# A change to a kernel

A Trainium2 kernel in Tile. Each change is traced through the code before it is run; then its result is given, and at the end why.

## The inputs

From the reference program:

~~~python
D_MODEL = 1024
BATCH = 1
SEQ = 512
DEPTH = 1
MEM_LEN = 256
CONV_W = D_MODEL
CONV_K = 3
SB_HEADS = 8
SB_HEAD_DIM = 128
SB_W = SB_HEADS * SB_HEAD_DIM
Q_BLOCK = 128
X_HEADS = 4
X_HEAD_DIM = D_MODEL // X_HEADS
D_FF = 2816
RMS_EPS = 1e-6
PROJ_SIZES = (CONV_W, CONV_W, CONV_W, SB_W, SB_W, SB_W, D_MODEL, D_MODEL)
kernel_name = 'hybrid_conv_stickbreak_macaron_layer'
_drawn_inputs = setup_inputs
def setup_inputs(seed: int = 0) -> dict:
    key = jax.random.key(seed)
    ks = jax.random.split(key, 21)
    f32 = jnp.float32
    def dense(k, shape):
        return jax.random.normal(k, shape, f32) * (shape[0] ** -0.5)
    def gain(k):
        return 1.0 + 0.01 * jax.random.normal(k, (D_MODEL,), f32)
    return {
        'x': jax.random.normal(ks[0], (BATCH, SEQ, D_MODEL), f32),
        'mem': jax.random.normal(ks[1], (BATCH, MEM_LEN, D_MODEL), f32),
        'g_ffn1': gain(ks[2]),
        'w_ffn1_gu': dense(ks[3], (D_MODEL, 2 * D_FF)),
        'w_ffn1_down': dense(ks[4], (D_FF, D_MODEL)),
        'g_mix': gain(ks[5]),
        'w_in': dense(ks[6], (D_MODEL, sum(PROJ_SIZES))),
        'b_gate': 0.01 * jax.random.normal(ks[7], (2 * D_MODEL,), f32),
        'conv_w': jax.random.normal(ks[8], (CONV_K, CONV_W), f32) * (CONV_K ** -0.5),
        'w_conv_out': dense(ks[9], (CONV_W, D_MODEL)),
        'w_attn_out': dense(ks[10], (SB_W, D_MODEL)),
        'w_o': dense(ks[11], (D_MODEL, D_MODEL)),
        'g_cross': gain(ks[12]),
        'g_mem': gain(ks[13]),
        'w_cq': dense(ks[14], (D_MODEL, D_MODEL)),
        'w_ckv': dense(ks[15], (D_MODEL, 2 * D_MODEL)),
        'w_co': dense(ks[16], (D_MODEL, D_MODEL)),
        'g_ffn2': gain(ks[17]),
        'w_ffn2_gu': dense(ks[18], (D_MODEL, 2 * D_FF)),
        'w_ffn2_down': dense(ks[19], (D_FF, D_MODEL)),
        'g_final': gain(ks[20]),
    }
def setup_inputs(seed=0):
    import zlib
    import numpy as np
    out = dict(_drawn_inputs(seed))
    spreads = {}
    factors = {'g_ffn1': 8.0,
     'g_mix': 6.147,
     'b_gate': 33.378,
     'g_cross': 64.0,
     'g_mem': 64.0,
     'g_ffn2': 64.0,
     'g_final': 34.837}
    for name, (base, spread) in spreads.items():
        noise = np.random.default_rng([zlib.crc32(name.encode()), seed]).standard_normal(out[name].shape)
        drawn = base * np.exp(spread * noise) if base else spread * noise
        out[name] = __import__('jax').numpy.asarray(drawn.astype(out[name].dtype))
    for name, factor in factors.items():
        out[name] = (out[name] * factor).astype(out[name].dtype)
    return out
~~~

## The kernel

This version passes the check below. Parts that the changes do not touch are left out, as marked.

~~~python
from contextlib import ExitStack, contextmanager
import concourse.bass as bass
import concourse.tile as tile
from concourse import mybir
from concourse._compat import with_exitstack
from concourse.masks import make_identity
F32 = mybir.dt.float32
F32R = mybir.dt.float32r
I32 = mybir.dt.int32
AF = mybir.ActivationFunctionType
ALU = mybir.AluOpType
AX = mybir.AxisListType
P = 128
S = 512
D = 1024
KC = D // P
M = 256
FF = 2816
FC = FF // P
HEADS = 8
XH = 4
EPS = 1e-6
G_FFN1, G_MIX, G_CROSS, G_MEM, G_FFN2 = (8 * i for i in range(5))
B_GC, B_GS = 40, 48
CW = 56
NCONST = 80
# ... lines 27 to 39 left out
WIDE = 1408
AHEAD = 2
UNITS_AHEAD, LOADS_AHEAD = 4, 5
@with_exitstack
def layer_kernel(ctx, tc, xt, xr, memt, consts, g_final, w_gu1, w_dn1, w_dt1, w_qk, w_v, w_cx, w_cb, w_gate,
                 w_mix, w_o, w_ck, w_cv, w_cq, w_co, w_gu2, w_dn2, w_dt2, out):
    nc = tc.nc
    cpool = ctx.enter_context(tc.tile_pool(name="cpool", bufs=1))
# ... lines 48 to 54 stand in the diff
            for name, n in bufs.items():
                pools[name] = s.enter_context(tc.tile_pool(name=nm(name), bufs=n, reuse_waits="tile"))
            yield
    names = {}
# ... lines 59 to 66 stand in the diff
        return psum.tile(list(shape), F32, tag="ps", name=nm("ps"))
    def zbank():
        return psum.tile([P, S], F32, tag="ps", name=nm("z"))
    cst = cpool.tile([P, NCONST], F32, name="cst")
    def col(base, i):
        return cst[:, base + i:base + i + 1]
    ident = cpool.tile([P, P], F32, name="ident")
    ones = cpool.tile([P, P], F32, name="ones")
    nc.gpsimd.memset(ones, 1.0)
# ... lines 76 to 78 left out
    for _ in range(8):
        nc.tensor.matmul(warm[:, :P], ones, ones, start=True, stop=True)
    make_identity(nc, ident)
    def mul(out_, a, b):
        nc.vector.tensor_tensor(out=out_, in0=a, in1=b, op=ALU.mult)
    def split_hi(hi, src, scale=None):
        if scale is None:
            nc.scalar.activation(hi, src, AF.Copy)
        else:
            nc.scalar.activation(hi, src, AF.Copy, scale=scale)
    def split_lo(lo, src, hi, scale=None):
        if scale is None:
            nc.vector.tensor_tensor(out=lo, in0=src, in1=hi.bitcast(F32), op=ALU.subtract)
# ... lines 92 to 100 stand in the diff
    def split_narrow(src, scale=None):
        t = act_tile(F32R)
        hi, lo = t[:, :M], t[:, M:]
        split_hi(hi, src, scale)
        split_lo(lo, src, hi, scale)
        return hi, lo
    def split_some(src, c):
        hi = act_tile(F32R)
        lo = act_tile(F32R)
# ... lines 110 to 112 left out
    def mm3(ps, wh, wl, xh, xl, first, last, **kw):
        nc.tensor.matmul(ps, wh, xh, start=first, stop=False, **kw)
        nc.tensor.matmul(ps, wh, xl, start=False, stop=False, **kw)
        nc.tensor.matmul(ps, wl, xh, start=False, stop=last, **kw)
    prog = []
    def step(fn, block=None, half=0, width=P):
        prog.append((fn, block, half, width))
    def run():
        order = [n for n, s in enumerate(prog) if s[1] is not None]
        blocks = []
        for n in order:
            if not any(b is prog[n][1] for b in blocks):
                blocks.append(prog[n][1])
# ... lines 126 to 146 stand in the diff
            while ready < min(want, len(order)):
                prepare(order[ready])
                ready += 1
            if block is None:
                fn()
            else:
                fn(*parts.pop(n))
                used += 1
        prog.clear()
    held = []
    def evacuate(fn):
        if held:
            held.append(fn)
        else:
            fn()
# ... lines 162 to 166 left out
        for fn in fns:
            fn()
    def tile_step(block, half, xs, evac, n=S, k0=0, ktot=KC, box=None):
        box = {} if box is None else box
        def fn(hi, lo):
            nk = hi.shape[1]
            if k0 == 0:
                box["ps"] = bank((P, n))
            ps = box["ps"]
            for k in range(nk):
                mm3(ps, hi[:, k, :], lo[:, k, :], *xs[k0 + k], k0 + k == 0, k0 + k == ktot - 1)
            if k0 + nk == ktot:
                evacuate(lambda: evac(ps))
        step(fn, block, half)
    def rows_steps(blocks, xs, ntok, evac):
        ps = {}
        for q in range(4):
            def fn(hi, lo, q=q):
                for t in range(ntok):
                    if q == 0:
                        ps[t] = bank()
                    c = slice(t * P, (t + 1) * P)
                    for k in range(2):
                        kk = 2 * q + k
                        xh, xl = xs[kk]
                        nc.tensor.matmul(ps[t], xh[:, c], hi[:, k, :], start=kk == 0, stop=False)
                        nc.tensor.matmul(ps[t], xh[:, c], lo[:, k, :], start=False, stop=False)
                        nc.tensor.matmul(ps[t], xl[:, c], hi[:, k, :], start=False, stop=kk == KC - 1)
                    if q == 3:
# ... lines 196 to 205 stand in the diff
            sq = self.square(h)
            if self.acc is None:
                self.acc = sq
            else:
                nc.vector.tensor_tensor(out=self.acc, in0=self.acc, in1=sq, op=ALU.add)
        def reduce(self, last=None):
            nt = self.n // P
            ps = zbank()
            parts = [self.acc] if last is None else [self.acc, last]
            for part in parts:
                for t in range(nt):
                    nc.tensor.matmul(ps[:, t:t + 1], part[:, t * P:(t + 1) * P], ones[:, 0:1],
                                     start=part is self.acc and t == 0, stop=part is parts[-1],
                                     skip_group_check=True)
            self.newton(ps[:, :nt])
        def newton(self, sums):
            nt = self.n // P
            v = spool.tile([P, nt], F32, tag="nv", name=nm("nv"))
            nc.vector.tensor_scalar(out=v, in0=sums, scalar1=1.0 / D, scalar2=EPS, op0=ALU.mult, op1=ALU.add)
            yi = spool.tile([P, nt], I32, tag="nyi", name=nm("nyi"))
            nc.vector.tensor_scalar(out=yi, in0=v.bitcast(I32), scalar1=1, scalar2=None,
                                    op0=ALU.logical_shift_right)
            y0 = spool.tile([P, nt], I32, tag="ny0", name=nm("ny0"))
            nc.vector.tensor_scalar(out=y0, in0=yi, scalar1=-1.0, scalar2=float(0x5F3759DF),
                                    op0=ALU.mult, op1=ALU.add)
            y = y0.bitcast(F32)
            for _ in range(3):
                a = spool.tile([P, nt], F32, tag="na", name=nm("na"))
                nc.vector.scalar_tensor_tensor(out=a, in0=y, scalar=-0.5, in1=y, op0=ALU.mult, op1=ALU.mult)
                b = spool.tile([P, nt], F32, tag="nb", name=nm("nb"))
                nc.vector.tensor_tensor(out=b, in0=a, in1=v, op=ALU.mult)
                y2 = spool.tile([P, nt], F32, tag="ny", name=nm("ny"), bufs=8)
                nc.vector.scalar_tensor_tensor(out=y2, in0=b, scalar=1.5, in1=y, op0=ALU.add, op1=ALU.mult)
                y = y2
            self.cols = y
        def diagonal(self):
            self.dg = act_tile(F32R), act_tile(F32R)
            for t in range(self.n // P):
                hi, lo = (d[:, t * P:(t + 1) * P] for d in self.dg)
# ... lines 245 to 261 left out
    class Unit:
        def __init__(self, fn, need=-1):
            self.fn, self.need, self.parts = fn, need, None
    class Plan:
        def __init__(self):
            self.steps, self.units, self.loads, self.loaded = [], [], [], 0
        def step(self, fn):
            self.steps.append((fn, None))
# ... lines 270 to 275 left out
        def start_loads(self, upto):
            while self.loaded < min(upto, len(self.loads)):
                self.loads[self.loaded]()
                self.loaded += 1
        def run(self):
            made = 0
            place = {id(u): n for n, u in enumerate(self.units)}
            for fn, last in self.steps:
                if last is not None:
                    while made < min(place[id(last)] + 1 + UNITS_AHEAD, len(self.units)):
                        x = self.units[made]
                        self.start_loads(x.need + 1 + LOADS_AHEAD)
                        x.parts = x.fn()
                        made += 1
# ... lines 290 to 302 stand in the diff
        EARLY = {1: ("x1", 1), 2: ("x2", None), 5: ("x1", "x3", "x1"), 3: ("x3", 1), 6: ("x1", "x1", "x2"),
                 7: ("x3", None), 4: ("x2", None)}
        LATE = {**EARLY, 2: ("x2", "x2", "x1"), 6: ("x1", None), 4: ("x1", None)}
        DMA_ONLY = {**EARLY, 5: ("x1", 2), 6: ("x1", 3), 4: ("x1", None)}
        def unit(self, i, u):
            tiles = [x for x in self.chain[i] if isinstance(x, str)]
            return self.plan.unit(lambda: self.make(i, u), max(self.at[x, u] for x in tiles))
# ... lines 310 to 317 stand in the diff
            if len(then) == 2:
                src, dst = (self.t[k, u] for k in then)
                nc.vector.tensor_tensor(out=dst, in0=dst, in1=src, op=ALU.add)
            elif then[0] is not None:
                nc.gpsimd.dma_start(out=x, in_=self.src[u][then[0]], accum_op=ALU.add)
            return [(hi[:, j:j + self.n], lo[:, j:j + self.n]) for j in range(0, m, self.n)]
    def mm_strassen(ps, sides, units, first, last, **kw):
        parts = [x for u in units for x in u.parts]
        for k, ((ah, al), (bh, bl)) in enumerate(zip(sides, parts)):
# ... lines 327 to 372 stand in the diff
            def evac(i, t, ps):
                t2 = t + 2
                plus, minus = ([c[:, x:x + 1] for x in range(4)] for c in (r.cols, negr))
                if i == 1:
                    copy(("g", t), ps, plus[t])
# ... lines 378 to 384 left out
                elif i == 6:
                    fused(a["u", t], ps, minus[t])
                    mul(a["g", t], a["g", t], a.pop(("u", t)))
                elif i == 7:
                    fused(a["u", t2], ps, minus[t2])
                elif i == 4:
                    copy(("g", t2), ps, plus[t2], AF.Silu)
# ... lines 392 to 398 stand in the diff
                    nc.tensor.transpose(out=ps[:, n * P:(n + 1) * P], in_=a["g", t][:, chunk * P:(chunk + 1) * P],
                                        identity=ident)
                nc.scalar.activation(e[:, 2 * c:2 * c + 2, :].rearrange("p k c -> p (k c)"), ps, AF.Copy)
            nc.vector.tensor_tensor(out=e[:, 4:7:2, :], in0=e[:, 1:4:2, :],
                                    in1=e[:, 0:1, :].to_broadcast([P, 2, 256]), op=ALU.subtract)
            nc.vector.tensor_tensor(out=e[:, 5, :], in0=e[:, 6, :], in1=e[:, 1, :], op=ALU.add)
            nc.vector.tensor_tensor(out=e[:, 7, :], in0=e[:, 5, :], in1=e[:, 2, :], op=ALU.subtract)
            nc.gpsimd.dma_start(out=spilled[:, :, place, :], in_=e[:, 1:, :])
        place, late, row = 0, None, 0
        for b, (_, n) in enumerate(BLOCKS):
# ... lines 409 to 415 stand in the diff
                    w.load(x, u)
# ... lines 417 to 424 stand in the diff
                if opens:
                    banks[name] = bank((P, n))
                ps = banks[name]
                sides = [tuple(x[:, k * 256 + t * P:k * 256 + (t + 1) * P] for x in parts[i]) for k in range(4)]
                mm_strassen(ps, sides, us, opens, True, skip_group_check=not opens)
                evac(i, t, ps)
            for p, i in enumerate(UP):
                if p in turns:
                    plan.step(turns[p])
                if b == 0:
                    plan.unit(lambda i=i: make_side(i), -1)
                us = [w.unit(i, u) for u in range(units)]
                for t in range(2):
                    plan.steps.append((lambda i=i, us=us, t=t, banks=banks, n=n, evac=evac:
                                       product(i, us, t, banks, n, evac), us[-1]))
            m = n // P // 2
            late = [lambda a=a, j=j, m=m, p=place + j: turn(a, j, m, p) for j in range(m)]
            place += m
        for job in late:
# ... lines 444 to 456 stand in the diff
                box["raw"] = side_tile(F32)[:, :m * 256]
                nc.sync.dma_start(out=box["raw"], in_=spilled[:, SIDE.index(i), a:a + m, :].rearrange("p n c -> p (n c)"))
            def make():
                sign = -1.0 if i == 6 else None
                hi, lo = (side_tile(F32R)[:, :m * 256] for _ in range(2))
                split_hi(hi, box["raw"], sign)
                split_lo(lo, box["raw"], hi, sign)
                return hi, lo
            return plan.unit(make, plan.load(load))
        def evac(i, t, ps):
# ... lines 467 to 474 stand in the diff
            if opens and a == 0:
                banks[name] = bank()
            ps = banks[name]
            sides = [tuple(x[:, k * 256 + t * P:k * 256 + (t + 1) * P] for x in sd.parts) for k in range(m)]
            mm_strassen(ps, sides, us, opens and a == 0, a + m == n, skip_group_check=not opens)
            if a + m == n:
                evac(i, t, ps)
        cuts = list(range(0, n, 4))
# ... lines 483 to 489 stand in the diff
            us = []
            for u in range(a // 2, (a + m + 1) // 2):
                for x, first in (("x1", 1), ("x3", 5), ("x2", 2)):
                    if i == first:
                        w.load(x, u)
# ... lines 495 to 548 stand in the diff
    negones = pools["c"].tile([P, P], F32R, name="negones")
    negtri = pools["c"].tile([P, P], F32R, name="negtri")
    nc.vector.tensor_scalar(out=ones_r, in0=ones, scalar1=1.0, scalar2=None, op0=ALU.mult)
    def late_constants():
# ... lines 553 to 565 left out
    def ev_q(hd, ps):
# ... lines 567 to 570 left out
    def ev_k(hd, ps):
# ... lines 572 to 574 left out
    qk_blocks = [w_qk[hd] for hd in range(HEADS)]
    def q_step(hd):
        tile_step(qk_blocks[hd], 0, xm, lambda ps: ev_q(hd, ps))
    def k_step(hd):
        tile_step(qk_blocks[hd], 1, xm, lambda ps: ev_k(hd, ps))
# ... lines 580 to 602 left out
        nc.scalar.activation(t, t, AF.Exp, scale=-1.0)
# ... lines 604 to 610 left out
        hi, lo = wide_tile(F32R), wide_tile(F32R)
# ... lines 612 to 623 left out
        t, sp, after = sps.pop(hd)
# ... lines 625 to 677 left out
    def ev_gate(m, j, ps, sig=True):
        t = act_tile()
        mul(t, ps, rm.row)
# ... lines 681 to 683 left out
    def sigmoid(m, j):
        nc.scalar.activation(gates[m, j], gates[m, j], AF.Sigmoid, bias=col((B_GC, B_GS)[j], m))
    gate_blocks = [w_gate[m] for m in range(KC)]
    def gate_step(m, j, sig=True):
# ... lines 688 to 695 stand in the diff
    values(0)
    cb_blocks = [w_cb[i] for i in range(KC // 2)]
    for hd in range(HEADS):
        late = hd < LATE
        step(lambda hd=hd: scores(hd))
        if hd < HEADS - 1:
            q_step(hd + 1)
            k_step(hd + 1)
# ... lines 704 to 707 left out
        tile_step(cx, 0, xm, ev_cc)
        step(lambda hd=hd: sticks(hd))
        tile_step(cx, 1, xm, lambda ps, hd=hd: ev_cx(hd, ps))
        tile_step(cb_blocks[hd // 2], hd % 2, xm, lambda ps, late=late: ev_cb(late, ps))
        step(lambda hd=hd, late=late: gather(hd, late))
        if hd == 3:
            values(1)
    step(lambda: (sigmoid(0, 0), sigmoid(0, 1)))
    def split_late(i):
        for lst in (ys, yc):
            lst[i] = split(lst[i])
    for m in range(1, KC):
        gate_step(m, 0)
        gate_step(m, 1)
        if m - 1 < LATE:
            step(lambda i=m - 1: split_late(i))
    mg = []
    def ev_conv_out(m, ps):
        mul(gates[m, 0], gates[m, 0], ps)
    def ev_attn_out(m, ps):
        g, f = gates.pop((m, 1)), gates.pop((m, 0))
        mul(g, g, ps)
        nc.vector.tensor_tensor(out=f, in0=f, in1=g, op=ALU.add)
        mg.append(split(f))
    for m in range(KC):
        block = w_mix[m]
        tile_step(block, 0, yc, lambda ps, m=m: ev_conv_out(m, ps))
        tile_step(block, 1, ys, lambda ps, m=m: ev_attn_out(m, ps))
# ... lines 736 to 753 stand in the diff
            tile_step(block, j, mg, lambda ps, m=2 * i + j: after_mixer(m, ps))
            if i == 0 and j == 0:
                step(load_mem)
            if i == 1 and j == 0:
                step(split_mem)
            if i == 3 and j == 0:
                step(rmem.reduce)
    step(hold)
# ... lines 762 to 772 left out
    for u in range(XH):
        block = w_ck[u]
# ... lines 775 to 787 left out
    def softmax(hd):
        for two in range(2):
# ... lines 790 to 807 left out
            for i in range(2):
                half = e[:, i * M:(i + 1) * M]
                nc.vector.tensor_scalar(out=half, in0=half, scalar1=rec[:, i:i + 1], scalar2=None, op0=ALU.mult)
                es[hd, 2 * two + i] = half
    def turn(hd):
        pt = [bank(), bank()]
        for t in range(4):
            for mc in range(2):
                nc.tensor.transpose(out=pt[mc][:, t * P:(t + 1) * P], in_=es[hd, t][:, mc * P:(mc + 1) * P],
                                    identity=ident)
# ... lines 818 to 838 left out
    step(lambda: mix(0))
    step(lambda: turn(1))
    step(lambda: softmax(2))
    cq_steps(3)
    step(lambda: mix(1))
    step(lambda: turn(2))
    step(lambda: softmax(3))
    cross_values(1)
# ... lines 847 to 853 stand in the diff
    for i in range(KC // 2):
        block = w_co[i]
# ... lines 856 to 904 stand in the diff
    return np.ascontiguousarray(
        w.reshape(k // P, P, n // 256, 2, P).transpose(2, 1, 3, 0, 4).reshape(n // 256, P, -1))
def _paired(a, b):
    import numpy as np
    k, n = a.shape
    both = np.stack([w.reshape(k // P, P, n // P, P).transpose(2, 1, 0, 3) for w in (a, b)], axis=2)
    return np.ascontiguousarray(both.reshape(n // P, P, -1))
# ... lines 912 to 914 left out
    for ks, (n, m) in ((k1, n1), (k1, n2), (k2, n2), (k2, n1)):
# ... lines 916 to 931 left out
def kernel(**inputs):
# ... lines 933 to 936 left out
    cb, cc, cx, q, k, v, gc, gs = (i["w_in"][:, D * n:D * (n + 1)] for n in range(8))
    def chan(a):
        return a.reshape(-1, P).T
    consts = np.concatenate(
        [chan(i[n]) for n in ("g_ffn1", "g_mix", "g_cross", "g_mem", "g_ffn2", "b_gate")]
        + [chan(i["conv_w"])], axis=1)
    dn1, dt1 = _down(i["w_ffn1_down"])
# ... lines 944 to 950 stand in the diff
        "w_gu1": _up(i["w_ffn1_gu"]),
        "w_dn1": dn1,
        "w_dt1": dt1,
        "w_qk": _paired(q, k),
# ... lines 955 to 970 left out
    for name, a in arrays.items():
        a = np.ascontiguousarray(a)
        feed[f"in_{name}"] = a
        args.append(nc.dram_tensor(f"in_{name}", a.shape, mybir.dt.from_np(a.dtype), kind="ExternalInput").ap())
    args.append(nc.dram_tensor("out_t", (S // P, P, D), F32, kind="ExternalOutput").ap())
# ... lines 976 to 979 left out
~~~

## The check

Each version is built for the chip and then run in the instruction-level simulator with its race detector on. The run must end, and the outputs must be finite and agree with the reference within bounds. A version can fail by a data race, a semaphore race, a deadlock, NaN or inf, wrong values, a read of memory that it has not written, or a refusal by the build. The simulator fills memory that was never written with NaN and refuses most reads of bytes that still belong to an earlier tile. Tile gives a tile its slot at its first write; tiles of one tag take their slots in the order in which the code first writes them, while other ready work may be reordered; a deadlock over slots is found when the kernel is built. The race detector takes semaphore waits and drains, with what follows from them, as order. Queue order serves between TensorE's matmuls and transposes, except in the row-tile case below; on another engine it does not order a compute instruction's write after an earlier compute instruction's read, whatever the distance. It also counts as data races, when nothing orders them, two engines on one PSUM bank and 32-partition quadrant, reads included; two matmuls from different row tiles of one tiling mode into one bank and quadrant; and two Pool instructions in which different Q7 cores both read or both write the same 16 partitions, the cores being counted from each operand's start partition. A wait on an engine's compute instruction covers its earlier compute instructions. Most reads of SBUF or PSUM bytes last written under another tensor's name are refused, padding included.

## Change 1, to the kernel above

~~~diff
--- before.py
+++ after.py
@@ -48,7 +48,13 @@
     spool = ctx.enter_context(tc.tile_pool(name="spool", bufs=4))
     psum = ctx.enter_context(tc.tile_pool(name="psum", bufs=8, space=bass.MemoryType.PSUM))
     dram = ctx.enter_context(tc.tile_pool(name="dram", bufs=1, space=bass.MemoryType.DRAM))
+    kept = ctx.enter_context(tc.tile_pool(name="kept", bufs=1))
+    KEPT = dict(x1=((P, 1024), 4), whi=((P, 1024), 3), wlo=((P, 1024), 3), E=((P, 4, S), 2), A=((P, S), 8),
+                first=((P, 1024), 2))
     pools = {}
+    def kept_tile(tag, dt=F32):
+        shape, n = KEPT[tag]
+        return kept.tile(list(shape), dt, tag=tag, name=nm(tag), bufs=n)
     @contextmanager
     def phase(**bufs):
         with ExitStack() as s:
@@ -59,8 +65,14 @@
     def nm(base):
         names[base] = names.get(base, 0) + 1
         return f"{base}{names[base]}"
-    def act_tile(dt=F32, shape=(P, S)):
-        return pools["a"].tile(list(shape), dt, tag="A", name=nm("a"))
+    def act_tile(dt=F32):
+        return pools["a"].tile([P, S], dt, tag="a", name=nm("a"))
+    def front():
+        out = [(kept_tile("A", F32R), kept_tile("A", F32R)) for _ in range(4)]
+        for _ in range(2):
+            t = kept_tile("E", F32R)
+            out += [(t[:, 0, :], t[:, 1, :]), (t[:, 2, :], t[:, 3, :])]
+        return out
     def wide_tile(dt=F32):
         return pools["a"].tile([P, WIDE], dt, tag="Z", name=nm("w"), bufs=3)
     def bank(shape=(P, S)):
@@ -92,9 +104,8 @@
         else:
             nc.vector.scalar_tensor_tensor(out=lo, in0=src, scalar=scale, in1=hi.bitcast(F32),
                                            op0=ALU.mult, op1=ALU.subtract)
-    def split(src, scale=None):
-        hi = act_tile(F32R)
-        lo = act_tile(F32R)
+    def split(src, scale=None, room=None):
+        hi, lo = room or (act_tile(F32R), act_tile(F32R))
         split_hi(hi, src, scale)
         split_lo(lo, src, hi, scale)
         return hi, lo
@@ -126,21 +137,21 @@
         raws, parts = [], {}
         def load():
             block = blocks[len(raws)]
-            raw = pools["w"].tile([P, 2048], F32, tag="raw", name=nm("raw"), bufs=2)
-            nc.sync.dma_start(out=raw[:, :block.shape[-1]], in_=block)
-            raws.append(raw)
+            raws.append([])
+            for half in range(2):
+                raw = kept_tile("x1")
+                nc.sync.dma_start(out=raw, in_=block[:, half * 1024:(half + 1) * 1024])
+                raws[-1].append(raw)
         def prepare(n):
             _, block, half, width = prog[n]
             at = next(i for i, b in enumerate(blocks) if b is block)
             while len(raws) < min(at + 2, len(blocks)):
                 load()
-            m = block.shape[-1] // 2
-            hi = pools["w"].tile([P, 1024], F32R, tag="whi", name=nm("whi"))
-            lo = pools["w"].tile([P, 1024], F32R, tag="wlo", name=nm("wlo"))
-            src = raws[at][:, half * m:(half + 1) * m]
-            split_hi(hi[:, :m], src)
-            split_lo(lo[:, :m], src, hi[:, :m])
-            parts[n] = tuple(t[:, :m].rearrange("p (k c) -> p k c", c=width) for t in (hi, lo))
+            hi, lo = kept_tile("whi", F32R), kept_tile("wlo", F32R)
+            src = raws[at][half]
+            split_hi(hi, src)
+            split_lo(lo, src, hi)
+            parts[n] = tuple(t.rearrange("p (k c) -> p k c", c=width) for t in (hi, lo))
         ready = used = 0
         for n, (fn, block, _, _) in enumerate(prog):
             want = 0 if n == 0 else used + 1 if block is None else used + 1 + AHEAD
@@ -196,10 +207,10 @@
                         evacuate(lambda t=t: evac(t, ps[t]))
             step(fn, blocks[q // 2], q % 2, 512)
     class Norm:
-        def __init__(self, n=S):
-            self.n, self.acc = n, None
+        def __init__(self, n=S, room=act_tile):
+            self.n, self.acc, self.room = n, None, room
         def square(self, h):
-            sq = act_tile()[:, :self.n]
+            sq = self.room()[:, :self.n]
             nc.scalar.activation(sq, h, AF.Square)
             return sq
         def add(self, h):
@@ -290,13 +301,12 @@
                 fn()
     class Weights:
         STARTS = {"x1": 0, "x2": 3, "x3": 2}
-        def __init__(self, plan, tiles, n, chain):
-            self.plan, self.src, self.n, self.t, self.at, self.chain = plan, tiles, n, {}, {}, chain
+        def __init__(self, plan, tiles, n, chain, tags):
+            self.plan, self.src, self.n, self.t, self.at, self.chain, self.tags = plan, tiles, n, {}, {}, chain, tags
             self.size = [q[0].shape[-1] for q in tiles]
         def load(self, x, u):
             def fn():
-                tag = x if u < 4 or x == "x2" else x + "b"
-                t = pools["w"].tile([P, 1024], F32, tag=tag, name=nm(x), bufs=xbufs[tag])[:, :self.size[u]]
+                t = weight_tile(self.tags[x] + ("b" if u >= 4 and x != "x2" else ""))[:, :self.size[u]]
                 nc.sync.dma_start(out=t, in_=self.src[u][self.STARTS[x]])
                 self.t[x, u] = t
             self.at[x, u] = self.plan.load(fn)
@@ -310,8 +320,8 @@
         def make(self, i, u):
             x, *then = self.chain[i]
             x = self.t[x, u]
-            hi, lo = (pools["w"].tile([P, 1024], F32R, tag=tag, name=nm(tag), bufs=xbufs["w"])
-                      for tag in ("whi", "wlo"))
+            parity["n"] += 1
+            hi, lo = (weight_tile(tag + ("" if parity["n"] % 5 < 3 else "b"), F32R) for tag in ("whi", "wlo"))
             m = self.size[u]
             split_hi(hi[:, :m], x)
             split_lo(lo[:, :m], x, hi[:, :m])
@@ -327,46 +337,61 @@
             nc.tensor.matmul(ps, ah, bh, start=first and k == 0, stop=False, **kw)
             nc.tensor.matmul(ps, ah, bl, start=False, stop=False, **kw)
             nc.tensor.matmul(ps, al, bh, start=False, stop=last and k == len(parts) - 1, **kw)
-    xbufs = dict(x1=4, x1b=2, x2=3, x3=4, x3b=2, w=5)
-    def up(g, r, w_gu, begin, norm):
+    xbufs = dict(x1b=2, x2=3, x3=4, x3b=2, whib=2, wlob=2)
+    parity = {"n": 0}
+    def weight_tile(tag, dt=F32):
+        if tag in KEPT:
+            return kept_tile(tag, dt)
+        return pools["w"].tile([P, 1024], dt, tag=tag, name=nm(tag), bufs=xbufs[tag])
+    def side_tile(dt=F32R):
+        return pools["s"].tile([P, 1024], dt, tag="side", name=nm("s"))
+    def up(g, r, w_gu, begin, source, norm):
         plan, parts = Plan(), {}
         spilled = dram.tile([P, 7, len(PAIRS), 256], F32, name=nm("spilled"))
         negr = spool.tile([P, 4], F32, tag="negr", name=nm("negr"))
         def half(t):
             return t.rearrange("p (k c) -> p k c", c=256)
         box = {}
-        def prepare():
-            x = [pools["e"].tile([P, 4, S], F32, tag="E", name=nm("x")) for _ in range(2)]
+        def operands():
+            x = box["x"] = [kept_tile("E") for _ in range(2)]
             box["a11"], box["a21"], box["a12"], box["a22"] = (x[k][:, :, s:s + 256] for k in range(2) for s in (0, 256))
-            for k in range(KC):
-                nc.scalar.activation(x[k // 4][:, k % 4, :], h[k], AF.Copy, scale=col(g, k))
-                if k == 3:
-                    make_side(1)
+            return x
+        def scale(ks):
+            for k in ks:
+                x = box["x"][k // 4][:, k % 4, :]
+                nc.scalar.activation(x, source[k] if source else x, AF.Copy, scale=col(g, k))
         def make_side(i):
-            if i in parts:
+            a11, a21, a12, a22 = (box[k] for k in ("a11", "a21", "a12", "a22"))
+            hi, lo = (kept_tile("first", F32R), kept_tile("first", F32R)) if i == 1 else (side_tile(), side_tile())
+            parts[i] = hi, lo
+            if i in (1, 2):
+                for k in range(4):
+                    x = source[4 * (i - 1) + k][:, :256] if source else box["x"][i - 1][:, k, :256]
+                    c, gain = slice(k * 256, (k + 1) * 256), col(g, 4 * (i - 1) + k)
+                    split_hi(hi[:, c], x, gain)
+                    split_lo(lo[:, c], x, hi[:, c], gain)
+                if i == 2:
+                    scale(range(KC))
                 return
-            a11, a21, a12, a22 = (box[k] for k in ("a11", "a21", "a12", "a22"))
             def sum_(out, a, b, op):
                 nc.gpsimd.tensor_tensor(out=out, in0=a, in1=b, op=op)
             if i == 5:
-                box["v"] = half(pools["w"].tile([P, 1024], F32, tag="wlo", name=nm("v"), bufs=xbufs["w"]))
+                box["v"] = half(weight_tile("wlob"))
                 sum_(box["v"], a22, a21, ALU.subtract)
                 sum_(a21, a11, a21, ALU.subtract)
                 sum_(a11, box["v"], a11, ALU.add)
                 sum_(a12, a11, a12, ALU.subtract)
-            src = {1: a11, 2: a12, 5: box.get("v"), 3: a12, 6: a11, 7: a21, 4: a22}[i]
+            src = {5: box.get("v"), 3: a12, 6: a11, 7: a21, 4: a22}[i]
             sign = -1.0 if i == 6 else None
-            hi, lo = (pools["s"].tile([P, 1024], F32R, tag="side", name=nm("s")) for _ in range(2))
             split_hi(half(hi), src, sign)
             split_lo(half(lo), src, half(hi), sign)
-            parts[i] = hi, lo
-            if i == 2:
+            if i == 5:
                 norm()
                 nc.vector.tensor_scalar(out=negr, in0=r.cols, scalar1=-1.0, scalar2=None, op0=ALU.mult)
         def evac_of(n):
             a = {}
             def copy(key, ps, scale, func=AF.Copy):
-                a[key] = act_tile()[:, :n]
+                a[key] = kept_tile("A")[:, :n]
                 nc.scalar.activation(a[key], ps, func, scale=scale)
             def fused(out, ps, scale):
                 nc.vector.scalar_tensor_tensor(out=out, in0=ps, scalar=scale, in1=out, op0=ALU.mult, op1=ALU.add)
@@ -392,7 +417,7 @@
                     mul(a["g", t2], a["g", t2], a.pop(("u", t2)))
             return a, evac
         def turn(a, j, m, place):
-            e = pools["e"].tile([P, 8, 256], F32, tag="E", name=nm("e"))
+            e = kept_tile("E").rearrange("p k (a c) -> p (k a) c", c=256)
             for c, (chunk, order) in enumerate(((j, (2, 3, 0, 1)), (j + m, (0, 1, 2, 3)))):
                 ps = bank()
                 for n, t in enumerate(order):
@@ -409,7 +434,8 @@
             per = 1024 // n
             units = 4 // per
             w = Weights(plan, [[w_gu[row + q * units + u] for q in range(4)] for u in range(units)], n,
-                        Weights.EARLY if b else Weights.DMA_ONLY)
+                        Weights.EARLY if b else Weights.DMA_ONLY,
+                        dict(x1="x2" if b == 1 else "x1", x2="x2" if b > 1 else "x1", x3="x3"))
             row += 4 * units
             for x in w.STARTS:
                 for u in range(units):
@@ -417,8 +443,7 @@
             a, evac = evac_of(n)
             turns = dict(zip((1, 2), late)) if late is not None else {}
             if b == 0:
-                plan.step(begin(plan))
-                plan.step(prepare)
+                plan.step(lambda: begin(plan, operands()))
             banks = {}
             def product(i, us, t, banks, n, evac):
                 opens, name = i in OPENS, (BANK[i], t)
@@ -444,13 +469,11 @@
             plan.step(job)
         plan.run()
         return spilled
-    def down(spilled, ht, w_dn, w_dt, before, done):
+    def down(spilled, res, w_dn, w_dt, before, done, between={}):
         plan, n = Plan(), len(PAIRS)
         tiles = [[w_dn[q * (n // 2) + u] for q in range(4)] for u in range(n // 2)] + [[w_dt[q] for q in range(4)]]
-        w = Weights(plan, tiles, 512, Weights.LATE)
+        w = Weights(plan, tiles, 512, Weights.LATE, dict(x1="x3", x2="x2", x3="x1"))
         banks = {}
-        def side_tile(dt):
-            return pools["s"].tile([P, 1024], dt, tag="side", name=nm("s"))
         def side(i, a, m):
             box = {}
             def load():
@@ -467,8 +490,9 @@
             t2 = t + 2
             tok, half, f = {1: (t, 0, 0.5), 2: (t, 0, 0.5), 5: (t2, 1, -0.5), 3: (t, 1, -0.5), 6: (t, 1, -0.5),
                             7: (t2, 1, -0.5), 4: (t2, 0, 0.5)}[i]
-            o = ht[:, tok, half * 512:(half + 1) * 512]
-            nc.vector.scalar_tensor_tensor(out=o, in0=ps, scalar=f, in1=o, op0=ALU.mult, op1=ALU.add)
+            o = res(tok, half)
+            nc.vector.scalar_tensor_tensor(out=o, in0=ps.rearrange("p (m c) -> p m c", c=P), scalar=f, in1=o,
+                                           op0=ALU.mult, op1=ALU.add)
             done(i, t)
         def product(i, sd, us, a, m, t):
             opens, name = i in OPENS, (BANK[i], t)
@@ -483,7 +507,7 @@
         order = [(i, a) for i in DOWN[:2] for a in cuts[:-1]] + [(i, cuts[-1]) for i in DOWN[:2]]
         order += [(i, a) for i in DOWN[2:] for a in cuts]
         for place, (i, a) in enumerate(order):
-            if place == 2:
+            if place == 0:
                 plan.step(before)
             m = min(a + 4, n) - a
             sd = side(i, a, m)
@@ -495,54 +519,75 @@
                 us.append(w.unit(i, u))
             for t in range(2):
                 plan.steps.append((lambda i=i, sd=sd, us=us, a=a, m=m, t=t: product(i, sd, us, a, m, t), us[-1]))
+            if (i, a) in between:
+                plan.step(between[i, a])
         plan.run()
-    h_all = cpool.tile([P, KC, S], F32, name="h")
-    h = [h_all[:, k, :] for k in range(KC)]
-    r1 = Norm()
-    xm, rm = [], Norm()
-    def load_x(plan):
-        def chunks(a, b):
-            nc.sync.dma_start(out=h_all[:, a:b, :], in_=xt[a:b].rearrange("k p s -> p k s"))
-        def fn():
-            chunks(0, 2)
-            nc.sync.dma_start(out=cst, in_=consts)
-            chunks(2, 4)
-            plan.start_loads(2)
-            chunks(4, 6)
-            chunks(6, 8)
-        return fn
+    h_all = cpool.tile([P, KC, S // P, P], F32, name="h")
+    h = [h_all[:, k].rearrange("p t c -> p (t c)") for k in range(KC)]
+    def residual(tok, half):
+        return h_all[:, 4 * half:4 * half + 4, tok, :]
+    def token(tok):
+        return h_all[:, :, tok, :]
+    r1, rm = Norm(), Norm()
+    xm, room = [None] * KC, []
+    def load_x(plan, x):
+        order = []
+        def start(fn):
+            if order:
+                with tc.issue_after(order[-1].ins):
+                    order.append(fn())
+            else:
+                order.append(fn())
+        def quarter(k, s_):
+            start(lambda: nc.sync.dma_start(out=x[k][:, :, s_:s_ + 256],
+                                            in_=xt[4 * k:4 * k + 4, :, s_:s_ + 256].rearrange("k p s -> p k s")))
+        nc.gpsimd.dma_start(out=cst, in_=consts)
+        quarter(0, 0)
+        plan.start_loads(2)
+        quarter(1, 0)
+        plan.start_loads(4)
+        quarter(0, 256)
+        quarter(1, 256)
+        plan.start_loads(6)
+        nc.sync.dma_start(out=h_all, in_=xr)
+    def squares_of(tok, sums):
+        sq = side_tile(F32)
+        nc.scalar.activation(sq.rearrange("p (k c) -> p k c", c=P), token(tok), AF.Square, accum_out=sums[:, tok:tok + 1])
     def norm1():
-        ps = zbank()
-        for k in range(KC):
-            sq = act_tile()
-            nc.scalar.activation(sq, h[k], AF.Square)
-            for t in range(4):
-                nc.tensor.matmul(ps[:, t:t + 1], sq[:, t * P:(t + 1) * P], ones[:, 0:1], start=k == 0 and t == 0,
-                                 stop=k == KC - 1, skip_group_check=True)
-        r1.newton(ps[:, :4])
-    with phase(s=14, w=1):
-        with phase(e=2, a=8):
-            spilled = up(G_FFN1, r1, w_gu1, load_x, norm1)
-        with phase(h=1, a=2):
-            ht = pools["h"].tile([P, S // P, D], F32, name="ht1")
-            nc.gpsimd.dma_start(out=ht, in_=xr.rearrange("t p d -> p t d"))
-            sums = spool.tile([P, 4], F32, name="sums1", bufs=1)
-            def squares(i, t):
-                tok = {2: t, 4: t + 2}.get(i)
-                if tok is not None:
-                    sq = pools["a"].tile([P, D], F32, tag="sq", name=nm("sq"))
-                    nc.scalar.activation(sq, ht[:, tok, :], AF.Square, accum_out=sums[:, tok:tok + 1])
-            down(spilled, ht, w_dn1, w_dt1, lambda: None, squares)
-            rm.newton(sums)
-            for m in range(KC):
-                ps = bank()
-                for t in range(4):
-                    nc.tensor.transpose(out=ps[:, t * P:(t + 1) * P], in_=ht[:, t, m * P:(m + 1) * P], identity=ident)
-                nc.scalar.activation(h[m], ps, AF.Copy)
-    mixer_pools = phase(w=3, a=61, c=1)
+        sums = spool.tile([P, 4], F32, tag="sums1", name="sums0", bufs=2)
+        for tok in range(4):
+            squares_of(tok, sums)
+        r1.newton(sums)
+    turned = {}
+    def turn_tokens(ms, ts):
+        for m in ms:
+            if m not in turned:
+                turned[m] = bank()
+        for t in ts:
+            for m in ms:
+                nc.tensor.transpose(out=turned[m][:, t * P:(t + 1) * P], in_=h_all[:, m, t, :], identity=ident)
+    def split_turned(ms):
+        for m in ms:
+            ps = turned.pop(m)
+            xm[m] = split(ps, col(G_MIX, m), room[(m + 4) % KC])
+            nc.scalar.activation(h[m], ps, AF.Copy)
+    with phase(s=12, w=1):
+        spilled = up(G_FFN1, r1, w_gu1, load_x, None, norm1)
+        sums = spool.tile([P, 4], F32, tag="sums1", name="sums1", bufs=2)
+        def squares(i, t):
+            tok = {2: t, 4: t + 2}.get(i)
+            if tok is not None:
+                squares_of(tok, sums)
+        def upper():
+            room.extend(front())
+            for m in range(4, KC):
+                turn_tokens([m], range(4))
+                split_turned([m])
+        down(spilled, residual, w_dn1, w_dt1, lambda: None, squares,
+             {(2, 8): upper, (4, 4): lambda: turn_tokens(range(4), (0, 1))})
+        rm.newton(sums)
+    mixer_pools = phase(a=45, c=1)
     mixer_pools.__enter__()
-    for m in range(KC):
-        xm.append(split(h[m], col(G_MIX, m)))
     fence = pools["c"].tile([P, S], F32, name="fence")
     ceil = pools["c"].tile([P, S], F32, name="ceil")
     ones_r = pools["c"].tile([P, P], F32R, name="ones_r")
@@ -688,8 +733,24 @@
         tile_step(gate_blocks[m], j, xm, lambda ps: ev_gate(m, j, ps, sig))
     LATE = 5
     step(hold)
-    q_step(0)
-    k_step(0)
+    first = {}
+    def first_part(j, ks, hi=None, lo=None):
+        if hi is not None:
+            first[j] = bank(), hi, lo
+        ps, hi, lo = first[j]
+        for k in ks:
+            mm3(ps, hi[:, k, :], lo[:, k, :], *xm[k], k == 4, k == 3)
+        if ks[0] == 0:
+            evacuate(lambda: (ev_q, ev_k)[j](0, ps))
+    step(lambda: turn_tokens(range(4), (2,)))
+    step(lambda hi, lo: first_part(0, range(4, KC), hi, lo), qk_blocks[0], 0)
+    def lower():
+        turn_tokens(range(4), (3,))
+        split_turned(range(4))
+    step(lower)
+    step(lambda hi, lo: first_part(1, range(4, KC), hi, lo), qk_blocks[0], 1)
+    step(lambda: first_part(0, range(4)))
+    step(lambda: first_part(1, range(4)))
     step(rm.spread_and_release)
     step(late_constants)
     step(lambda: mul(row2, rm.row, rm.row))
@@ -736,18 +797,23 @@
     xc, rc = [], Norm()
     def after_mixer(m, ps):
         nc.vector.tensor_tensor(out=h[m], in0=ps, in1=h[m], op=ALU.add)
-        xc.append(split(h[m], col(G_CROSS, m)))
+        if not xc:
+            room[:] = front()
+        xc.append(split(h[m], col(G_CROSS, m), room[m]))
         rc.add(h[m])
     mx, rmem = [], Norm(M)
     def load_mem():
-        t = pools["w"].tile([P, KC, M], F32, tag="raw", name=nm("raw"), bufs=2)
-        nc.sync.dma_start(out=t, in_=memt.rearrange("p (k c) -> p k c", c=M))
-        mx.append(t)
+        for half in range(2):
+            t = kept_tile("x1").rearrange("p (k c) -> p k c", c=M)
+            nc.sync.dma_start(out=t, in_=memt[:, half * 1024:(half + 1) * 1024].rearrange("p (k c) -> p k c", c=M))
+            mx.append(t)
     def split_mem():
-        t = mx.pop()
+        raw = list(mx)
+        mx.clear()
         for k in range(KC):
-            mx.append(split_narrow(t[:, k, :], col(G_MEM, k)))
-            rmem.add(t[:, k, :])
+            t = raw[k // 4][:, k % 4, :]
+            mx.append(split_narrow(t, col(G_MEM, k)))
+            rmem.add(t)
     for i in range(KC // 2):
         block = w_o[i]
         for j in range(2):
@@ -847,7 +913,7 @@
     step(lambda: turn(3))
     step(lambda: mix(2))
     step(lambda: mix(3))
-    rf = Norm()
+    rf = Norm(room=lambda: kept_tile("A"))
     def after_cross(m, ps):
         nc.vector.tensor_tensor(out=h[m], in0=ps, in1=h[m], op=ALU.add)
         rf.add(h[m])
@@ -856,49 +922,44 @@
         for j in range(2):
             tile_step(block, j, os_, lambda ps, m=2 * i + j: after_cross(m, ps))
     run()
-    rf.reduce()
     mixer_pools.__exit__(None, None, None)
-    with phase(s=14, w=1):
-        with phase(e=2, a=8):
-            spilled = up(G_FFN2, rf, w_gu2, lambda plan: lambda: None, lambda: None)
-        with phase(h=1, a=2):
-            ht = pools["h"].tile([P, S // P, D], F32, name="ht2")
-            gain = pools["h"].tile([P, D], F32, name="gain")
-            nc.sync.dma_start(out=gain, in_=g_final.partition_broadcast(P))
-            sums2 = spool.tile([P, 8], F32, name="sums2", bufs=1)
-            def turn_back():
+    with phase(s=12, w=1):
+        spilled = up(G_FFN2, rf, w_gu2, lambda plan, x: None, h, rf.reduce)
+        gain = kept_tile("E").rearrange("p k c -> p (k c)")[:, :D]
+        nc.sync.dma_start(out=gain, in_=g_final.partition_broadcast(P))
+        sums2 = spool.tile([P, 8], F32, name="sums2", bufs=1)
+        def turn_back():
+            for m in range(KC):
+                ps = bank()
                 for t in range(4):
-                    for half in range(2):
-                        ps = bank()
-                        for m in range(4):
-                            nc.tensor.transpose(out=ps[:, m * P:(m + 1) * P],
-                                                in_=h[4 * half + m][:, t * P:(t + 1) * P], identity=ident)
-                        nc.scalar.activation(ht[:, t, half * 512:(half + 1) * 512], ps, AF.Copy)
-            def squares2(i, t):
-                tok, half = {2: (t, 0), 3: (t, 1), 7: (t + 2, 1), 4: (t + 2, 0)}.get(i, (None, None))
-                if tok is None:
-                    return
-                sq = pools["a"].tile([P, 512], F32, tag="sq", name=nm("sq"))
-                nc.scalar.activation(sq, ht[:, tok, half * 512:(half + 1) * 512], AF.Square,
-                                     accum_out=sums2[:, 4 * half + tok:4 * half + tok + 1])
-                if i in (2, 4):
-                    finish(tok)
-            def finish(tok):
-                ro = Norm(P)
-                both = spool.tile([P, 1], F32, tag="both", name=nm("both"))
-                nc.vector.tensor_tensor(out=both, in0=sums2[:, tok:tok + 1], in1=sums2[:, 4 + tok:5 + tok], op=ALU.add)
-                ro.newton(both)
-                for half in (1, 0):
-                    c = slice(half * 512, (half + 1) * 512)
-                    o = ht[:, tok, c]
-                    if half:
-                        mul(o, o, gain[:, c])
-                        nc.scalar.activation(o, o, AF.Copy, scale=ro.cols)
-                    else:
-                        nc.vector.scalar_tensor_tensor(out=o, in0=o, scalar=ro.cols, in1=gain[:, c], op0=ALU.mult,
-                                                       op1=ALU.mult)
-                    nc.sync.dma_start(out=out[tok][:, c], in_=o)
-            down(spilled, ht, w_dn2, w_dt2, turn_back, squares2)
+                    nc.tensor.transpose(out=ps[:, t * P:(t + 1) * P], in_=h[m][:, t * P:(t + 1) * P],
+                                        identity=ident)
+                nc.scalar.activation(h[m], ps, AF.Copy)
+        def squares2(i, t):
+            tok, half = {2: (t, 0), 3: (t, 1), 7: (t + 2, 1), 4: (t + 2, 0)}.get(i, (None, None))
+            if tok is None:
+                return
+            sq = kept_tile("A")
+            nc.scalar.activation(sq.rearrange("p (k c) -> p k c", c=P), residual(tok, half), AF.Square,
+                                 accum_out=sums2[:, 4 * half + tok:4 * half + tok + 1])
+            if i in (2, 4):
+                finish(tok)
+        def finish(tok):
+            ro = Norm(P)
+            both = spool.tile([P, 1], F32, tag="both", name=nm("both"))
+            nc.vector.tensor_tensor(out=both, in0=sums2[:, tok:tok + 1], in1=sums2[:, 4 + tok:5 + tok], op=ALU.add)
+            ro.newton(both)
+            for half in (1, 0):
+                c = slice(half * 512, (half + 1) * 512)
+                o, gh = residual(tok, half), gain[:, c].rearrange("p (k c) -> p k c", c=P)
+                if half:
+                    mul(o, o, gh)
+                    nc.scalar.activation(o, o, AF.Copy, scale=ro.cols)
+                else:
+                    nc.vector.scalar_tensor_tensor(out=o, in0=o, scalar=ro.cols, in1=gh, op0=ALU.mult,
+                                                   op1=ALU.mult)
+                nc.sync.dma_start(out=out[tok][:, c].rearrange("p (k c) -> p k c", c=P), in_=o)
+        down(spilled, residual, w_dn2, w_dt2, turn_back, squares2)
 def _tiles(w):
     import numpy as np
     k, n = w.shape
@@ -944,7 +1005,7 @@
     dn2, dt2 = _down(i["w_ffn2_down"])
     arrays = {
         "xt": i["x"][0].T.reshape(KC, P, S),
-        "xr": i["x"][0].reshape(S // P, P, D),
+        "xr": i["x"][0].reshape(S // P, P, KC, P).transpose(1, 2, 0, 3),
         "memt": i["mem"][0].T.reshape(KC, P, M).transpose(1, 0, 2).reshape(P, KC * M),
         "consts": consts,
         "g_final": i["g_final"].reshape(1, D),
~~~

### Trace

1. The diff, hunk by hunk.
 - New pool `kept` (bufs=1) with `KEPT` tags x1×4, whi×3, wlo×3, E×2, A×8, first×2.
 - `act_tile` takes tag "a"; `front()` hands out 8 A tiles and 2 E tiles as 8 hi/lo pairs.
 - `split` takes `room`. Raw weights move to two `x1` tiles per block; hi/lo to `whi`/`wlo`.
 - `Norm` takes `room`; `Weights` takes `tags`; `make` alternates `whi` and `whib` by `parity`.
 - `up`: operands in E tiles, loaded directly; gain applied in place; `first` pair for side 1.
 - `down`: residual through `res(tok, half)`, `before` at place 0, `between` hook.
 - `h_all` becomes [P, KC, 4, P]; `load_x` by quarters; `turn_tokens`, `split_turned`; first q/k products split.
 - Memory halves in `x1`; the last phase uses `h_all`, A and E; `xr` is transposed on the host.

2. Space. `kept` per partition: x1 16 KiB, whi 12, wlo 12, E 2×8=16, A 8×2=16, first 8; total 80 KiB. `h_all` is 16 KiB. Mixer: a=45 at 2 KiB is 90, Z 3×5632 B = 16.5 KiB; together 202.5 KiB. Constants: cst 320 B, ident 512, ones 512, pool c: fence 2048, ceil 2048, ones_r, negones, negtri 512 each, 5.5 KiB in all. That is about 209.3 KiB before spool, against the skill's ≈208 KiB usable.

3. Is 208 KiB the exact bound? Before: mixer a=61 is 122 KiB, Z 16.5, w: raw 16 + whi 12 + wlo 12 = 40, h 16, constants 1.3, c 5.5: 201.3 plus spool. The new mixer total is 90+16.5+80+16+1.3+5.5 = 209.3, 8 KiB more. The skill gives 224−16=208 as approximate. In bytes: 92160+16896+81920+16384+1344+5632 = 214336; 208 KiB is 212992. The excess is 1344 B with spool still to add.

4. Are any of these terms wrong? `a` holds `act_tile` at bufs 45: the pool call `pools[name] = ... bufs=n`, tile [P,512] F32 = 2048 B. Z has `bufs=3`, WIDE 1408×4=5632. KEPT "A" is (P,S) ×8 = 16384; E (P,4,S) ×2 = 16384; x1 4096×4; whi and wlo 4096×3 each; first 4096×2: 16384+12288+12288+16384+16384+8192 = 81920. Step 2 stands. Pool c lines seen are five tiles. Could the carveout be smaller than 16 KiB, since a kernel may choose its DMA scratch? The printed lines omit 955 to 970 and 976 to 979, where the context and any choice of scratch would stand. The FFN phase before the change gives a second reading: s=14 is 56 KiB, w: x1 16, x1b 8, x2 12, x3 16, x3b 8, whi 20, wlo 20 = 100; e 16; a 8×2=16; h 16; constants 1.3: 205.3 KiB plus spool. So the passing code never shows more than 208.

5. FFN after the change: kept 80, s=12 48, x1b 8, x2 12, x3 16, x3b 8, whib 8, wlob 8 = 60, h 16, constants 1.3: 205.3 KiB, again equal to the old phase. That equality with the old total suggests a layout fitted to a known bound; the mixer sum is 4 KiB above it. Whether the mixer fits may turn on a scratch size in omitted lines. A deliberate 45 for `a` points to a count fitted to the builder's limit, so the space question stays open rather than certain.

6. Input order. `load_x`: cst by gpsimd, quarters of x on sync, each [P,4,256] from `xt[4k:4k+4,:,s:s+256]`. `make_side(1)` reads x[0][:, k, :256] with `col(g,k)`: quarter(0,0) and cst are earlier accesses by tile name. Side 2 reads x[1][:, k, :256], then `scale(range(KC))` scales whole tiles in place, both column halves. Do sides 1 and 2 match a11, a12? a11 = x0 cols 0–255, a12 = x1 cols 0–255. They match. `make_side(5)` and later use scaled data.

7. Second `up`: `operands()` allocates E tiles; `source` = h, `scale` writes all of both before later sides read. Side 2 runs `scale` after its splits; UP order begins 1, 2, 5 as the printed dicts suggest, so a21 exists before 5. E tiles of mixer-era xc pairs are released before that, since their last reads are cq steps.

8. Norm timing. `norm()` now sits in side 5; after that side, `r.cols` is first read in `evac` of the first product. Products 1's evac for i == 1 does `copy(("g", t), ps, plus[t])`, with `r.cols` and `negr` bound at call. Does side 5 run before product 1 does? Plan.run makes units up to place(last)+1+UNITS_AHEAD. In b=0, order of units: side 1, its w units, side 2, its w units, side 5. n=256 gives per=4, units=1: units side1, w1, side2, w2, side5, w5. Product 1 last is w1 at place 1, so made < min(1+1+4)=6: side 5 (place 4) is made first. If n=512, units=2: side1, w, w, side2, w, w, side5 at 6; last place 2, bound 7, indices 0–6, included. n is a multiple of 256, so both close. `norm1` reads `h_all`, whose load `xr` is issued in `load_x` beforehand.

9. `squares_of` uses `side_tile(F32)`, [P,1024] viewed (k c), input `token(tok)` [P,8,P]: same shape. side_tile is the pool-s one, 12 slots, rotating. At norm1, side 2 and 5 tiles hold four; four squares make 8 and release at once. Sides 3, 6, 7, 4 then take their turn; two each over all seven, with 1 in `first`, needs 12: 2, 5, 3, 6, 7, 4 are six pairs. The squares' four slots rotate in between; 16 writes into 12 slots, with the freed ones reusable. For later BLOCKS the sides are read until the end, so sides 12 + squares freed early fit a free-pool slot allocator. s=12 is exactly enough.

10. The E tiles in `turn`: `e` reuses E after the operands' last read (side 4 made in block 0), while `late` runs in block 1. Slots free. A: evac_of uses at most 8 live: g and u for four tokens; block 1's copies wait for block 0's `turn` reads, issued at turns in (1,2) before block 1's evacs of that place. Turns at p=1,2 come after product UP[0] of block 1, whose `copy(("g", t))` needs A tiles. With g for four tokens live from the earlier block (u popped), 4 of 8 remain; the first product takes at most 2, so it closes.

11. `down` residual: ps viewed (m c) [P,4,P] against h_all[:, 4half:4half+4, tok, :]: shapes agree. `upper` at (2, 8): needs columns 512+ for all tokens finished, and transposes m=4..7. Half 1 is written by i = 5, 3, 6, 7; their finish precedes 2 if DOWN ends 2, 4, as squares' `2: t` and `4: t+2` suggest. `split_turned` then writes h[m] transposed in place while `squares_of` for tok reads token(tok) at all m: after `upper` overwrites m=4..7, squares at i==2 and i==4 read h_all[:, 4..7, tok, :], now channel-major.

12. Is (2, 8) before the evac of i=2? cuts for n=11 are 0, 4, 8; (2, 8) is the last cut with a+m==n, so evac and done(2, t) run for t=0,1 just before `upper`. For tokens 2, 3 `squares` runs at i=4, after `upper`. There token(2) at m=4..7 reads partition=channel, so `accum_out` sums over columns of transposed data: row p collects h[tokens 256..383, channel m·128+p], not token p's channels 512–1023. Lines `xm[m] = split(...)` then `nc.scalar.activation(h[m], ps, AF.Copy)` write all four 128-token slots. `turned`'s read of PSUM preserves old values elsewhere, not in h_all.

13. Does DOWN's order make 4 precede 2? The hooks `(2, 8): upper` and `(4, 4): turn_tokens(range(4), (0, 1))` decide. The second transposes half 0 of tokens 0, 1, which i=1 and 2 finish, so 2 is before 4 at cut 4, and i=4's last evac comes after cut 4. Old squares2 calls finish(t) at 2 and finish(t+2) at 4, agreeing. So 4 evacuates at (4, 8), after `upper`. Tokens 2 and 3 thus get half their mean square from other tokens and channels: a sum over the diagonal block's transposed entries, channel p across 128 tokens ×4 chunks.

14. How large is the deviation? Each sum still has 1024 terms of similar magnitude, but 512 are from different tokens; after g_ffn1 of 8 the FFN output dominates and token norms differ. The rm scale feeds the mixer for tokens 256–511. For a random residual the half-sum would differ by several percent from the true one, depending on the spread across channels; this reaches gates, convolution and attention, finite throughout.

15. Weighing. Fits and orders in steps 6–11 close. The mixer space is undecided by printed lines. The mean square of tokens 256–511 reads `h_all` after `split_turned` rewrote m=4..7, on every schedule, since Tile keeps this write-before-read order. The expected failure is finite wrong values, with a space refusal as the lesser possibility.

Verdict before the run: it gives wrong values (chance of passing: 14 in 100).

### Result

The version was refused by the build.

~~~text
ValueError: Not enough space for pool "c1" with 5.5 kb per partition, max_allocated=0 in MemoryType.SB. There was 2.21875 kb per partition left
  Pool allocated at kernel.py:62
  line 1038, in kernel: layer_kernel(tc, *args)
~~~

## Trying a fix

The build had 2.21875 KiB per partition left when pool "c1" asked for 5.5 KiB: `fence` and `ceil` at 2 KiB each, `ones_r`, `negones` and `negtri` at 0.5 each. Steps 2 and 3 found this shortage, which `kept` beside `a=45` creates. The `first` slots stand idle in the mixer, so they can supply the 4 KiB without cutting `a`. Steps 12 and 13 found a second fault, mended too: `upper` rewrites m=4..7 before the squares of tokens 2 and 3 at i=4.

~~~diff
--- before.py
+++ after.py
@@ -551,7 +551,9 @@
         plan.start_loads(6)
         nc.sync.dma_start(out=h_all, in_=xr)
-    def squares_of(tok, sums):
-        sq = side_tile(F32)
-        nc.scalar.activation(sq.rearrange("p (k c) -> p k c", c=P), token(tok), AF.Square, accum_out=sums[:, tok:tok + 1])
+    def squares_of(tok, sums, half=None):
+        src = token(tok) if half is None else residual(tok, half)
+        at = tok + 4 * (half or 0)
+        sq = side_tile(F32)[:, :D if half is None else S]
+        nc.scalar.activation(sq.rearrange("p (k c) -> p k c", c=P), src, AF.Square, accum_out=sums[:, at:at + 1])
     def norm1():
         sums = spool.tile([P, 4], F32, tag="sums1", name="sums0", bufs=2)
@@ -574,10 +576,12 @@
     with phase(s=12, w=1):
         spilled = up(G_FFN1, r1, w_gu1, load_x, None, norm1)
-        sums = spool.tile([P, 4], F32, tag="sums1", name="sums1", bufs=2)
+        sums = spool.tile([P, 8], F32, tag="sums1", name="sums1", bufs=2)
         def squares(i, t):
             tok = {2: t, 4: t + 2}.get(i)
             if tok is not None:
-                squares_of(tok, sums)
+                squares_of(tok, sums, 0)
         def upper():
+            for tok in range(4):
+                squares_of(tok, sums, 1)
             room.extend(front())
             for m in range(4, KC):
@@ -586,9 +590,10 @@
         down(spilled, residual, w_dn1, w_dt1, lambda: None, squares,
              {(2, 8): upper, (4, 4): lambda: turn_tokens(range(4), (0, 1))})
-        rm.newton(sums)
+        nc.vector.tensor_tensor(out=sums[:, :4], in0=sums[:, :4], in1=sums[:, 4:], op=ALU.add)
+        rm.newton(sums[:, :4])
     mixer_pools = phase(a=45, c=1)
     mixer_pools.__enter__()
-    fence = pools["c"].tile([P, S], F32, name="fence")
-    ceil = pools["c"].tile([P, S], F32, name="ceil")
+    fence = kept_tile("first")[:, :S]
+    ceil = kept_tile("first")[:, :S]
     ones_r = pools["c"].tile([P, P], F32R, name="ones_r")
     negones = pools["c"].tile([P, P], F32R, name="negones")
~~~

Pool c falls to 1.5 KiB, which fits in 2.21875 even if the eight sums widen `spool` slightly. The `first` tiles are free between the two calls of `up`. Half 1 is now squared before `upper` rewrites it, and half 0 at i=2 and i=4 as before. Remaining risks are left-out uses of `fence` and `ceil`, now slices, slot deadlocks among `side`, `A` or 45 `a` tiles, and faults that the refused build hid. Chance of passing: 64 in 100.

The patched version deadlocked.

~~~text
DeadlockException: Deadlock detected!
Tile a175_5823 (needed by I-5825, InstTensorTensor from kernel.py::103) is waiting for a slot of tag 'a' of pool 'a1' (bufs=45); all of that tag's slots are held by a112_4907, a113_4908, a114_4924, a115_4925, a129_5171, a130_5172, a131_5188, a132_5189, a138_5268, a139_5299, a142_5423, a143_5424, a144_5440, a145_5441, a146_5479, a147_5511, a148_5514, a149_5515, a150_5518, a151_5519, a152_5555, a153_5587, a154_5590, a155_5591, a156_5594, a157_5595, a158_5631, a159_5663, a160_5666, a161_5667, a162_5670, a163_5671, a164_5707, a165_5739, a166_5742, a167_5743, a168_5746, a169_5747, a170_5783, a171_5 [cut]
Tile whi141_6065 (needed by I-6067, InstActivation from kernel.py::98) is waiting for a slot of tag 'whi' of pool 'kept' (bufs=3); all of that tag's slots are held by whi136_5898, whi138_5966, whi140_6035.
[cut]
~~~

### A second try, on top of the first

The first try's space fault is gone; the deadlock it hid now shows. Names a138 to a175 repeat two gates and four `split_late` tiles per `m`, so a175 is likely the low half of `yc[4]`, its source still held. That makes 46 tiles for 45 slots, and moving `xm` to `kept` set it off. Later `ys` and `yc` take 32 and `gates` or `mg` 16: 48 with none spare. A repair must supply storage without space. The three `Z` slots look idle after the last head: each holds the gates of one m from 5, and then `mg` for m=6 and 7. That leaves 44 in `a` at a175 and at m=5. The `first` slots, free after the masks, take four of the memory's `split_narrow` tiles for the phase after.

~~~diff
--- before.py
+++ after.py
@@ -110,6 +110,7 @@
         split_lo(lo, src, hi, scale)
         return hi, lo
-    def split_narrow(src, scale=None):
-        t = act_tile(F32R)
+    def split_narrow(src, scale=None, t=None):
+        if t is None:
+            t = act_tile(F32R)
         hi, lo = t[:, :M], t[:, M:]
         split_hi(hi, src, scale)
@@ -726,6 +727,13 @@
         yc.append(s if late else split(s))
     gates = {}
+    gate_pairs = {}
+    def gate_room(m, j):
+        if m < 5:
+            return act_tile()
+        if m not in gate_pairs:
+            gate_pairs[m] = wide_tile()
+        return gate_pairs[m][:, j * S:(j + 1) * S]
     def ev_gate(m, j, ps, sig=True):
-        t = act_tile()
+        t = gate_room(m, j)
         mul(t, ps, rm.row)
         gates[m, j] = t
@@ -795,5 +803,9 @@
         mul(g, g, ps)
         nc.vector.tensor_tensor(out=f, in0=f, in1=g, op=ALU.add)
-        mg.append(split(f))
+        pair = None
+        if m >= 6:
+            w = wide_tile(F32R)
+            pair = w[:, :S], w[:, S:2 * S]
+        mg.append(split(f, room=pair))
     for m in range(KC):
         block = w_mix[m]
@@ -816,7 +828,9 @@
         raw = list(mx)
         mx.clear()
+        spare = [kept_tile("first", F32R) for _ in range(2)]
         for k in range(KC):
             t = raw[k // 4][:, k % 4, :]
-            mx.append(split_narrow(t, col(G_MEM, k)))
+            place = spare[k // 2][:, k % 2 * S:(k % 2 + 1) * S] if k < 4 else None
+            mx.append(split_narrow(t, col(G_MEM, k), place))
             rmem.add(t)
     for i in range(KC // 2):
~~~

At a175 the two gates of m=5 are no longer in `a`, so 44 of 45 are wanted. At the mix, m=5 peaks at 32 + 10 + 2 = 44, and later pairs take `Z` slots freed by the gates before them. SBUF totals do not change. The risks are the cross-attention phase's own count of `a` tiles, left-out users of `Z`, and values never yet run. Chance of passing: 62 in 100.

The patched version passed the check.

The run confirms that the patched version builds, ends and agrees with the reference; it was not run on a chip. The patch cures the space and slot faults and keeps `kept` and `a=45`; it gives up free `first` and `Z` slots, and no run tested the squares hunk alone. The uses of `Z`, `fence` and `ceil` rest on left-out lines. So does the count of 46 at a175, since the printed list of holders is cut. "Names a138 to a175 repeat" is false: the groups of six begin at a146. "None spare" understates: 48 is three over 45.

## Why change 1 failed

What decides is capacity: pools open together share one partition's bytes. The Trainium skill's SBUF page puts the usable part at about 208 KiB, and the build message shows the limit reached. Before the change the mixer's weight tiles took 40 KiB in a pool that closed with the phase. `kept` holds 80 KiB in every phase, and going from `a=61` to `a=45` returns only 32, so the mixer grew by 8.

The second fault is one of slots. A tag with fixed `bufs` must cover every tile that is live at once, and a tile whose slot is freed only by later work that waits for that tile, or for one after it in the tag's order, is never placed. `a=61` had spare slots once `xm` was dead; with `xm` in `kept` that reserve was gone.

The squares hunk follows a third rule: a tile rewritten in place no longer holds what a later reader expects. Before the change, `ht` and `h` were separate tiles. No run showed this fault.

On a chip. The build refuses this version, so no program exists and nothing reaches a chip.

The trace in hindsight. Steps 2 and 3 had the first answer: 214336 B against 212992 B, "with spool still to add". That sum recounts correctly. Step 4 then weakened it by asking whether the carveout might be smaller, and step 5 read "A deliberate 45" as a count fitted to the limit. Nothing printed supported either. Step 15 called the space "undecided" and put wrong values first, although a build refusal comes before any run.

No step counted the tiles of tag `a` live in the mixer. Step 10 counted the slots of `A`, and step 4 used 45 only as bytes; the deadlock of the first try came from there.

The fault of steps 12 and 13 was likely present: `squares_of(tok, sums)` at `i` 4 reads `token(tok)` after `upper` has rewritten `h[m]` for `m` 4 to 7. No run shows it, and the order in `DOWN` is inferred. The patched version takes half 1 in `upper` before the rewrite. Step 11 wrongly counts `i==2` among the reads after `upper`: `done(2, t)` runs before that hook, as step 12 then says.

To carry over. When a change moves per-phase tiles into a pool that lives through all phases, add up every phase again in bytes, and count the live tiles of every tag whose `bufs` it lowers; a sum over the skill's usable space before the small pools are added should lead the forecast.
